# A change to a kernel

A Trainium2 kernel in Tile. Each change is traced through the code before it is run; then its result is given, and at the end why.

## The inputs

From the reference program:

~~~python
D_MODEL = 1024
BATCH = 1
SEQ = 512
DEPTH = 2
N_META = 16
HEAD_DIM = 64
D_MIX = D_MODEL
GROUP_W = D_MIX // 4
N_HEADS = GROUP_W // HEAD_DIM
D_FF = 4 * D_MODEL
RET_CHUNK = 64
GLA_CHUNK = 16
ROPE_BASE = 10000.0
RWKV_DECAY_RANK = 64
RWKV_A_RANK = 64
RWKV_V_RANK = 32
RWKV_G_RANK = 160
S5_CH = 16
S5_GROUPS = GROUP_W // S5_CH
S5_STATE = 64
NORM_EPS = 1e-6
RWKV_LN_EPS = 64e-5
RET_COLS = 4 * GROUP_W
HGRN_COLS = 4 * GROUP_W
RWKV_SPLITS = (GROUP_W, GROUP_W, GROUP_W, RWKV_DECAY_RANK, RWKV_A_RANK, RWKV_G_RANK)
RWKV_COLS = sum(RWKV_SPLITS)
S5_COLS = GROUP_W
N_IN = RET_COLS + HGRN_COLS + RWKV_COLS + S5_COLS
kernel_name = 'hybrid_parallel_heads_ret_hgrn2_rwkv7_s5'
_first_inputs = setup_inputs
_narrow_inputs = setup_inputs
~~~

The reference program's inputs, by name, type and shape:

~~~text
x: float32 [1, 512, 1024]
meta_tokens: float32 [16, 1024]
norm_mix_g: float32 [2, 1024]
w_in: float32 [2, 1024, 3360]
hgrn_lb_logits: float32 [2, 256]
hgrn_norm_g: float32 [2, 64]
rwkv_mu: float32 [2, 1056]
rwkv_w0: float32 [2, 256]
rwkv_w_up: float32 [2, 64, 256]
rwkv_a0: float32 [2, 256]
rwkv_a_up: float32 [2, 64, 256]
rwkv_g_up: float32 [2, 160, 256]
rwkv_k_k: float32 [2, 256]
rwkv_k_a: float32 [2, 256]
rwkv_r_k: float32 [2, 4, 64]
rwkv_ln_w: float32 [2, 256]
rwkv_ln_b: float32 [2, 256]
rwkv_v0: float32 [1, 256]
rwkv_v_down: float32 [1, 256, 32]
rwkv_v_up: float32 [1, 32, 256]
s5_a_re: float32 [2, 16, 64]
s5_a_im: float32 [2, 16, 64]
s5_log_dt: float32 [2, 16]
s5_b_re: float32 [2, 16, 64, 16]
s5_b_im: float32 [2, 16, 64, 16]
s5_c_re: float32 [2, 16, 16, 64]
s5_c_im: float32 [2, 16, 16, 64]
s5_d: float32 [2, 256]
s5_glu_w: float32 [2, 256, 256]
s5_glu_b: float32 [2, 256]
w_out: float32 [2, 1024, 1024]
norm_ffn_g: float32 [2, 1024]
w_ffn_up: float32 [2, 1024, 4096]
w_ffn_down: float32 [2, 4096, 1024]
norm_f_g: float32 [1024]
~~~

## The kernel

This version passes the check below. Parts that the changes do not touch are left out, as marked.

~~~python
import math, contextlib, numpy as np
import concourse.bass as bass
import concourse.tile as tile
from concourse import mybir
F32=mybir.dt.float32; F32R=mybir.dt.float32r; U8=mybir.dt.uint8; I32=mybir.dt.int32
AF=mybir.ActivationFunctionType; ALU=mybir.AluOpType
T=528; NM=16; PADT=48; TP=576
def consts():
    c={}
    c['ident']=np.eye(128,dtype=np.float32)
    c['onesb']=np.kron(np.eye(2),np.ones((64,64))).astype(np.float32)
    s=np.arange(64)
    rho=(s[:,None]<=s[None,:]); al=(s[:,None]<s[None,:])
    c['gmask']=np.tile(np.concatenate([rho,al],1),(2,1)).astype(np.float32)
    m1=(s[:,None]//32==s[None,:]//32)&(s[:,None]%32<16)&(s[None,:]%32>=16)
    c['m1']=np.tile(m1,(2,1)).astype(np.float32)
    rows=np.arange(12)
    c['dmask']=np.repeat((rows[:,None]//4==np.arange(3)[None,:]),64,1).astype(np.float32)
    f=np.arange(128); w=np.arange(64)
    c['hmask']=np.stack([(f[:,None]//(2*m)==w[None,:]//m)&((f[:,None]//m)%2==0) for m in (1,2,4,8,16,32)],1).astype(np.float32)
    c['causal']=(f[:,None]<=f[None,:]).astype(np.float32)
    half=32
# ... lines 23 to 29 left out
    c['cs']=np.stack([cs,sn],1).astype(f32)
    g=np.ones((128,3,8)); e=np.ones((128,3,8))
    for si,(t0,C,L) in enumerate(LSEGS):
        for u in range(2*C):
            for h in range(2):
                p=-(t0+L*(u%C)+np.arange(L)+1.0)*lg[2*(u//C)+h]
                g[:L,si,2*u+h]=np.exp(p); e[:L,si,2*u+h]=64e-6*np.exp(2*p)
    c['gtab']=g.astype(f32); c['etab']=e.astype(f32)
    c['ind']=np.stack([((rows[:,None]%4)//2==a)&(rows[:,None]%2==f[None,:]//64) for a in range(2)],1).astype(np.float32)
    return c
SEGS=((0,3),(3,6),(6,9))
C05=float(np.float32(math.exp(-0.5)))
class Env:
    pass
import heapq, collections
STEP=1; WARM=6500.0; LEAST=3200.0; SWITCH=.092; KEEP=1.5; WCOLS=256; WCOST=.112; WSAFE=.4; FLB=2; NPRE=3; TURNS=10; NPS=[3,3,1,1]
class _Engine:
    def __init__(s,eng,name,sched): s.eng=eng; s.name=name; s.sched=sched
    def __getattr__(s,op):
        f=getattr(s.eng,op)
        def g(*a,**k): s.sched.record(s.name,op,f,a,k)
        return g
class _Op:
    __slots__=("e","op","f","a","k","deps","pre","cost","succ","ready","cols","nbytes","chain","label","pri","order","mode","at")
TICK=10.24/3
def _box(x):
    sh=x.tensor.shape; st=[1]*len(sh)
    for i in range(len(sh)-2,-1,-1): st[i]=st[i+1]*sh[i+1]
    o=x.offset; dims=[(s,n) for s,n in x.ap if n>1 and s]
    hi=o+sum(s*(n-1) for s,n in dims)
    lo=[]; r=o
    for s in st: lo.append(r//s); r%=s
    up=list(lo)
    for s,n in dims:
        d=next((i for i in range(len(st)) if s%st[i]==0 and sh[i]>1),None)
        if d is None or up[d]+s//st[d]*(n-1)>=sh[d]: return (o,hi,None)
        up[d]+=s//st[d]*(n-1)
    return (o,hi,tuple(zip(lo,up)))
def _meet(a,b):
    if a[0]>b[1] or b[0]>a[1]: return False
    if a[2] is None or b[2] is None: return True
    return all(p<=w and v<=q for (p,q),(v,w) in zip(a[2],b[2]))
def _within(a,b):
    if a==b: return True
    if a[2] is None or b[2] is None: return False
    return all(v<=p and q<=w for (p,q),(v,w) in zip(a[2],b[2]))
class Sched:
    def __init__(s,tc):
        s.tc=tc; nc=s.nc=tc.nc
        s.clk={n:.57 for n in ("tensor","vector","scalar","gpsimd","sync")}; s.queue=(.57,0.0); s.recent=[]; s.tiling=(None,None); s.bank={}; s.tag={}; s.idle=None
        s.prev={}; s.tags={}; s.psum=set(); s.done={}; s.label=''; s.pri=None; s.after=set()
        s.start()
        for n in s.clk: setattr(s,n,_Engine(getattr(nc,n),n,s))
    def __getattr__(s,n): return getattr(s.nc,n)
    def start(s): s.ops=[]; s.wr={}; s.rd={}; s.users={}; s.first={}
    def tile(s,pool,pn,shape,dt,name,tag,bufs,psum=False):
        x=pool.tile(shape,dt,name=name,tag=tag,bufs=bufs)
        n=x.tensor.name
        if psum: s.psum.add(n); s.bank[n]=x; s.tag[n]=tag
        s.tags.setdefault((pn,tag),(bufs,[]))[1].append(n)
        return x
    def record(s,e,op,f,a,k):
        o=_Op(); o.e=e; o.op=op; o.mode=o.at=None; o.f=f; o.a=a; o.k=k; o.succ=[]; o.cols=o.nbytes=0; o.ready=0.0; o.chain=None; o.label=s.label; o.pri=s.pri
        if s.pri is not None: s.pri+=1
        out=k["out"] if "out" in k else a[0]
        ins=[x for x in list(a)+list(k.values()) if hasattr(x,"tensor") and x is not out]
        n=1
        for d in out.shape[1:]: n*=d
        price(o,out,ins,n)
        i=len(s.ops); deps=set()
        if op=="matmul":
            t=(out.tensor.name,out.offset)
            if k.get("start"): s.first[t]=i
            else: o.chain=s.first.get(t)
        if op=="matmul" and not k.get("start") or op=="copy_predicated": ins.append(out)
        for x,w in [(y,0) for y in ins]+[(out,1)]:
            t=x.tensor.name
            b=(0,1<<40,((0,1<<40),)) if t in s.psum else _box(x)
            W=s.wr.setdefault(t,[]); R=s.rd.setdefault(t,[])
            for c,j in W:
                if j!=i and _meet(b,c): deps.add(j)
            if w:
                for c,j in R:
                    if j!=i and _meet(b,c): deps.add(j)
                s.wr[t]=[(c,j) for c,j in W if not _within(c,b)]+[(b,i)]
                s.rd[t]=[(c,j) for c,j in R if j==i or not _within(c,b)]
            else: R.append((b,i))
            u=s.users.setdefault(t,[])
            if not u or u[-1]!=i: u.append(i)
            o.ready=max(o.ready,s.done.get(t,0.0))
        o.deps=deps; o.order=s.after-deps; s.ops.append(o)
    def run(s,key,back=False):
        ops=s.ops; N=len(ops)
        clk={e:0.0 for e in s.clk} if back else dict(s.clk); hw,dma=(0.0,0.0) if back else s.queue; mode,place=s.tiling; recent=collections.deque(s.recent); act=sum(x for _,x in recent); idle=[0]*N
        ready={e:[] for e in clk}; late={e:[] for e in clk}
        left=[len(o.succ if back else o.pre) for o in ops]; at=[0.0 if back else o.ready for o in ops]; T=[0.0]*N; Z=[0.0]*N
        push=heapq.heappush; pop=heapq.heappop
        for i,o in enumerate(ops):
            if not left[i]: push(late[o.e],(at[i],i))
        for _ in ops:
            t=1e18
            for x in clk:
                p=late[x]; r=ready[x]
                while p and p[0][0]<=clk[x]:
                    i=pop(p)[1]; push(r,(key[i],i))
                u=clk[x] if r else p[0][0] if p else 1e18
                if u<t: t=u; e=x
            p=late[e]; r=ready[e]
            while p and p[0][0]<=t:
                i=pop(p)[1]; push(r,(key[i],i))
            if e!="tensor" or back: i=pop(r)[1]; o=ops[i]; c=o.cost
            else:
                x=r[0]
                if ops[x[1]].mode!=mode:
                    y=min((y for y in r if y[0]<x[0]+KEEP and ops[y[1]].mode==mode),default=None)
                    if y is not None: x=y
                if x is r[0]: pop(r)
                else: r.remove(x); heapq.heapify(r)
                i=x[1]; o=ops[i]; c=o.cost
                if s.idle is not None:
                    p=clk[e]; n=0
                    while n<32:
                        while recent and recent[0][0]<p-TICK: act-=recent.popleft()[1]
                        if p+WCOST<=t:
                            if act<WARM: recent.append((p,WCOLS)); act+=WCOLS; n+=1
                            p+=WCOST
                            continue
                        while recent and recent[0][0]<t-TICK: act-=recent.popleft()[1]
                        if act>=LEAST: break
                        recent.append((t,WCOLS)); act+=WCOLS; n+=1; t+=WCOST; p=t
                    idle[i]=n
                    if n: mode=(128,128)
                if o.mode!=mode: c+=SWITCH
                elif o.at is not None and o.at!=place: c=c/2+.006
                mode=o.mode; place=o.at
                recent.append((t,o.cols)); act+=o.cols
            T[i]=t
            if o.nbytes:
                clk[e]=t+.06
                if back: hw=max(hw,t)+max(o.cost,o.nbytes/360e3); z=hw+.65
                else: hw=max(hw,t)+o.cost; z=dma=max(dma,hw+(.784 if e=="scalar" else .65))+o.nbytes/360e3
            else:
                z=clk[e]=t+c
            Z[i]=z
            for j,l in (o.pre if back else o.succ):
                if z+l>at[j]: at[j]=z+l
                left[j]-=1
                if not left[j]: push(late[ops[j].e],(at[j],j))
        return T,Z,(clk,(hw,dma),(mode,place),list(recent),idle)
    def flush(s,turns=0):
        ops=s.ops
        last={}
        for (pn,tag),(bufs,names) in s.tags.items(): last.setdefault(pn,[]).extend(names[-bufs:])
        for (pn,tag),(bufs,names) in s.tags.items():
            for q,t in enumerate(names):
                if t not in s.users: continue
                if q>=bufs: before=[names[q-bufs]]
                else: before=last.get(pn-1,[]) if isinstance(pn,int) else []
                mine=set(s.users[t]); old=set(i for x in before for i in s.users.get(x,[])); at=max([s.done.get(x,0.0) for x in before],default=0.0)
                for i in s.users[t]:
                    if not ops[i].deps&mine: ops[i].deps|=old; ops[i].ready=max(ops[i].ready,at)
        for o in ops: o.pre=[(j,lat(ops[j],o)) for j in o.deps]+[(j,-1e9) for j in o.order]
        for i,o in enumerate(ops):
            for j,l in o.pre: ops[j].succ.append((i,l))
        chain=lambda x: [o.pri-1e9 if o.pri is not None else x[i if o.chain is None else o.chain] for i,o in enumerate(ops)]
        best=None; key=list(range(len(ops)))
        def attempt(key,n):
            nonlocal best
            for it in range(n):
                if it: key=chain([-z for z in s.run([-z for z in Z],True)[1]])
                T,Z,state=s.run(key); m=max(Z)
                if best is None or m<max(best[1]): best=T,Z,state
        attempt(key,1)
        if turns:
            best=None; attempt(chain([-z for z in s.run([-z for z in s.run(key)[1]],True)[1]]),turns)
        T,Z,(s.clk,s.queue,s.tiling,s.recent,idle)=best
        for t in s.users: s.done[t]=max(Z[i] for i in s.users[t])
        for k,i in s.keep_warm(T,idle):
            if k is None: o=ops[i]; e=o.e; x=o.f(*o.a,**o.k)
            else: e="tensor"; x=s.nc.tensor.matmul(s.bank[k][:,:WCOLS],s.idle[:,:128],s.idle[:,:WCOLS],start=True,stop=True)
            if e in s.prev: s.tc.add_manual_dep(x.ins,s.prev[e].ins.name,mybir.DependencyInfo(mybir.DependencyClass.NoSync,mybir.DependencyReason.DATA),reason="order")
            s.prev[e]=x
        s.start()
    def keep_warm(s,T,idle):
        ops=s.ops; order=sorted((t,i) for i,t in enumerate(T))
        first={}
        for t,i in order:
            o=ops[i]
            if o.e=="tensor":
                n=(o.k["out"] if "out" in o.k else o.a[0]).tensor.name
                if n not in first: first[n]=t
        free={}
        for (pn,tag),(bufs,names) in s.tags.items():
            if names[0] not in s.psum: continue
            for q,n in enumerate(names):
                if n in first:
                    old=names[q-bufs] if q>=bufs else None
                    free[n]=0.0 if old is None else s.done.get(old,0.0)
        by={}
        for n in free: by.setdefault(s.tag[n],[]).append((first[n],n))
        for x in by.values(): x.sort()
        out=[]; at=dict.fromkeys(by,0)
        for t,i in order:
            if idle[i]:
                for g,x in by.items():
                    while at[g]<len(x) and x[at[g]][0]<t: at[g]+=1
                f,n=min(((free[x[at[g]][1]],x[at[g]][1]) for g,x in by.items() if at[g]<len(x)),default=(1e9,None))
                p=t-WCOST*idle[i]
                for _ in range(idle[i]):
                    if f+WSAFE<=p: out.append((n,i))
                    p+=WCOST
            out.append((None,i))
        return out
AFTER={"vector":.07,"scalar":.05,"tensor":.165,"gpsimd":.0}
WAIT={"vector":.034,"scalar":.035,"tensor":.054,"gpsimd":.079,"sync":.02}
def lat(p,c):
    if p.nbytes: return .92
    if p.e=="tensor" and c.e=="tensor": return 0.0
    return AFTER[p.e]+(.104 if p.e==c.e=="vector" else .092 if p.e==c.e=="scalar" else WAIT[c.e])
def price(o,out,ins,n):
    e=o.e; op=o.op; d=lambda x: math.prod(x.shape[1:])
    if op=="dma_start":
        flat=all(all(p[0]==q[0]*q[1] for p,q in zip(x.ap[1:],x.ap[2:])) for x in (out,ins[0]))
        o.nbytes=4*n*out.shape[0]; o.cost=.457 if flat or out.shape[0]<64 and out.space!=ins[0].space else .63; return
    if e=="tensor":
        up=lambda x: 32 if x<=32 else 64 if x<=64 else 128
        start=lambda x: x.offset//math.prod(x.tensor.shape[1:])
        K=ins[0].shape[0]; M=out.shape[0]; o.mode=(up(K),up(M)); o.at=(start(ins[0]),start(out)) if min(o.mode)<128 else None
        w=.0045+M/1200.0
        if op=="transpose": o.cols=n*K/128.0; o.cost=w
        elif ins[0].dtype==F32R: o.cols=n*K/128.0; o.cost=max(w,n/2250.0+.004)
        else: o.cols=2*n*K/128.0; o.cost=max(2*w,n/600.0+.003)
        return
    ps=any(str(x.space).endswith(bass.MemoryType.PSUM) for x in ins)
    n=max([n]+[d(x) for x in ins])
    if e=="vector":
        if op=="tensor_tensor_scan": o.cost=.06+n*.00213
        elif op=="copy_predicated": o.cost=.06+n*.00143
        elif op=="reciprocal": o.cost=.11+n*.0063
        elif op in ("tensor_scalar","tensor_copy"): o.cost=.115+n*(.00104 if ps else .0006)
        else: o.cost=.135+n*.00103 if ps else .1+n*.00112
    elif e=="scalar": o.cost=.14+n*.00084+.06*(len(ins)>1)
    elif op=="memset": o.cost=.06+n*.00083
    elif o.k.get("op")==ALU.pow: o.cost=.19+.2035*n
    elif op=="tensor_copy": o.cost=.4+n*.00065
    else: o.cost=.37+n*(.00157 if o.k.get("op")==ALU.subtract else .00205)
def c4(x):
    return x.rearrange("p a (c t) -> p a c t",t=64)
def fl2(x):
    return x.rearrange("p u t -> p (u t)")
def fl(x):
    return x.rearrange("p a c t -> p a (c t)")
def head_rsqrt(E,tag,sq,k,nm,mx,t,u):
# ... lines 283 to 285 left out
    for c in range(k):
        for a in range(2):
            nc.tensor.matmul(p[:,c,a],sq[:,a,64*c:64*c+64],E.onesb[:,0::64],start=True,stop=True)
    nc.vector.tensor_scalar(out=t,in0=p.rearrange("p c a h -> p (c a h)"),scalar1=mx,scalar2=None,op0=ALU.max)
    nc.gpsimd.tensor_tensor(out=t,in0=t,in1=E.mhalf[0:64,0:4*k],op=ALU.pow)
    yield
# ... lines 292 to 296 left out
    for a in range(2):
        q=E.ps([128,64*k],f"hq{a}"+nm,tag)
        nc.tensor.matmul(q,E.ind[:4*k,a],u.rearrange("p c t -> p (c t)"),start=True,stop=True)
        r.append(q)
    return r
def tm_norm(E,po,P,eps,nm,center,tg,scale=1.0/64):
# ... lines 303 to 319 left out
def back(E,tag,xs,pt,n,nm):
    t=E.ps([128,n],f"bk{pt}{tag}{nm}",tag)
    for e,P,x in xs:
        E.nc.tensor.transpose(t[:,e:e+P],x[:P,128*pt:128*pt+128],E.ident[:P,:P])
    return t
LSEGS=((0,1,16),(16,2,128),(272,2,128))
def units(x,L):
    return x.rearrange("p a (c t) -> p (a c) t",t=L)
def tmajor(E,tag,src,L,nm):
    U=src.shape[1]
    p=E.ps([L,U,128],"tm"+nm,tag)
    for u in range(U): E.nc.tensor.transpose(p[:,u],src[:,u],E.ident)
    return p
def lin_attn(E,tag,sg,si,AT,Q,K,v,ds,tot,S,scale,eps,tk,tx,ty):
# ... lines 334 to 338 left out
    xf=x.rearrange("p u h d -> p (u h) d")
    if ds is not None:
        nc.gpsimd.tensor_tensor(out=xf,in0=v.rearrange("p u (h d) -> p (u h) d",h=2),in1=ds.unsqueeze(2).to_broadcast([L,2*U,64]),op=ALU.mult)
    yield
    p=E.ps([128,U,64],"kv"+sg,tag)
    for u in range(U):
        if si==2 and u%2: continue
        for hp in range(2):
            q=slice(64*hp,64*hp+64)
            mm(p[q,u],kt[:,u,q],v[:,u,q],start=True,stop=True)
    pv=p.rearrange("p (a c) d -> p a c d",a=2)
    for hp in range(2):
        q=slice(64*hp,64*hp+64)
        if si==0: nc.scalar.copy(S[q,0,:,hp],pv[q,:,0])
        else:
            for c in range(2 if si==1 else 1):
                if tot is None: TT(out=S[q,i0+c+1,:,hp],in0=S[q,i0+c,:,hp],in1=pv[q,:,c],op=ALU.add)
                else:
                    for a in range(2):
# ... lines 358 to 363 left out
    pf=po.rearrange("p u h d -> p (u h) d")
    if ds is None: nc.scalar.copy(xf,pf)
    else: TT(out=xf,in0=pf,in1=xf,op=ALU.add)
    vv=E.sb([128,2*U],"nv"+sg,"nv"+sg[0],1)[:L]
# ... lines 368 to 376 left out
def gated(E,tag,sg,si,x,g,out):
    nc=E.nc
    t0,C,L=LSEGS[si]; U=2*C
    g_,gz=g
    nc.scalar.activation(g_,gz,AF.Tanh,scale=0.5)
    nc.vector.scalar_tensor_tensor(out=g_,in0=g_,scalar=1.0,in1=gz,op0=ALU.add,op1=ALU.mult)
    p=E.ps([128,2,C*L],"bk"+sg,tag)
    for u in range(U): nc.tensor.transpose(p[:,u//C,L*(u%C):L*(u%C)+L],x[:,u].rearrange("p h d -> p (h d)"),E.ident[:L,:L])
    for a in range(2): out(a,t0,C*L,p[:,a],g_[:,a])
    yield
def states(E,tag,sg,S,k):
    if S is None:
        S=E.sb([128,k+1,2,64],f"S{sg}",tag)
        E.nc.gpsimd.memset(S[:,0],0.0)
    else: E.nc.scalar.copy(S[:,0],S[:,k])
    return S
def hgrn(E,load,par,out,layer,tag="hg"):
    nc=E.nc
    TT=nc.vector.tensor_tensor; STT=nc.vector.scalar_tensor_tensor; TS=nc.vector.tensor_scalar; ACT=nc.scalar.activation
    mm=nc.tensor.matmul
    S=E.sb([128,4,2,2,64],f"Sh{layer}","Sh"); nc.gpsimd.memset(S,0.0)
    A={}; Bd={}
# ... lines 399 to 401 left out
    for si,(t0,C,L) in enumerate(LSEGS):
# ... lines 403 to 406 left out
        Q=load("q",si,"h0"); f_=load("f",si,"h1"); v=load("i",si,"h2")
# ... lines 408 to 414 left out
        F=f_
# ... lines 416 to 418 left out
        QK=st("QK","h4")
        nc.gpsimd.tensor_tensor(out=QK,in0=Q,in1=K,op=ALU.mult)
        TT(out=Q,in0=Q,in1=F,op=ALU.mult)
        AT=A[L]; B=Bd[L]
# ... lines 423 to 425 left out
        def bd(m):
            for hp in range(2):
                q=slice(64*hp,64*hp+64)
                nc.scalar.copy(B[q,:,hp].rearrange("p u (b t) -> p u b t",t=m),Qu.rearrange("p u (b z t) -> p u b z t",z=2,t=m)[q,:,:,1])
# ... lines 430 to 432 left out
        while m<L:
            half=m==64; R=64 if half else L; nb=L//(2*m)
            if li: bd(m); yield
            P=E.ps([R,2*U,L//2],f"lv{m}{sg}",tag)
# ... lines 437 to 442 left out
            N=2*n//(2*m)
# ... lines 444 to 457 left out
        def fin(si=si,sg=sg,x=x,n=n):
            yield
            g=(E.sb([128,2,n],"g"+sg,"h1"),load("g",si,"h3"))
            yield from gated(E,tag,sg,si,x,g,lambda a,t0,w,o,g: out(a,t0,w,o,par['ng'],g))
        if si==0: first=fin()
        else:
            if si==1: yield from first
            yield from fin()
def ret(E,load,cs,out,layer,tag="mx"):
    nc=E.nc
    TT=nc.vector.tensor_tensor; STT=nc.vector.scalar_tensor_tensor; ACT=nc.scalar.activation
    mm=nc.tensor.matmul
    S=E.sb([128,4,2,2,64],f"Sr{layer}","s6"); nc.gpsimd.memset(S,0.0)
    for si,(t0,C,L) in enumerate(LSEGS):
# ... lines 472 to 478 left out
        for nm,ta,tb_ in (("q","s1","s2"),("k","s3","s10")):
            qk.append((load(nm,si,ta),load(nm+"s",si,tb_)))
        yield
        vt=E.sb([128,U,128],"tv"+sg,"s8")[:L]
# ... lines 483 to 487 left out
        Q,K=units(qk[0][0],L),units(qk[1][0],L)
        AT=E.sb([L,U,2,L],"AT"+sg,"s5")
        yield
        for u in range(U):
            P=[E.ps([L,L],f"rs{hp}{u}{sg}",tag) for hp in range(2)]
# ... lines 493 to 500 left out
def rwkv(E,load,par,wts,out,layer,vfirst,tag="rw"):
    nc=E.nc
    TT=nc.vector.tensor_tensor; STT=nc.vector.scalar_tensor_tensor; TS=nc.vector.tensor_scalar; ACT=nc.scalar.activation
    mm=nc.tensor.matmul; V=nc.vector
    c3=lambda x:x.rearrange("p a (c t) -> p (a c) t",t=64)
    def dims(i):
        c0,c1=SEGS[i]
        k=c1-c0; sg=f"L{layer}c{c0}"
        def st(shape,nm,tg=None,bufs=1): return E.sb(shape,f"{nm}_{sg}",tg or "R"+nm,bufs)
        return c0,k,64*k,64*c0,sg,4*k,2*k,st
    at=dict(early=0,rest=0,main=0,fin=0); X_={}; Y_={}
    def early():
        for sn in range(len(SEGS)):
# ... lines 514 to 537 left out
            W=st([128,2*k,65],"W")
# ... lines 539 to 549 left out
    def main():
        Zs=None
        for sn in range(len(SEGS)):
# ... lines 553 to 559 left out
            wl=st([128,2*k,1],"wl"); nc.gpsimd.tensor_copy(wl,W[:,:,64:65])
            for hp,q in enumerate(ha):
                STT(out=rv[q,:,1+hp,:],in0=c3(kk)[q],scalar=-1.0,in1=W[q,:,0:64],op0=ALU.mult,op1=ALU.mult)
                TT(out=bv[q,:,hp,:],in0=c3(aa)[q],in1=Wi[q],op=ALU.mult)
            TT(out=rav[:,:,:,0,:],in0=c4(r),in1=W[:,:,1:65].rearrange("p (a c) t -> p a c t",a=2),op=ALU.mult)
            TT(out=kx,in0=kx,in1=g_,op=ALU.mult)
            for hp,q in enumerate(ha): TT(out=bv[q,:,1-hp,:],in0=c3(kx)[q],in1=Wi[q],op=ALU.mult)
            yield
            Gm=st([128,k,4,128],"Gm")
            Gh=Gm.rearrange("p c (a h) t -> p c a h t",h=2)
            Gf=Gm.rearrange("p c h t -> p (c h) t")
            for pt in range(2):
                G=[E.ps([128,k,128],f"G{hp}{pt}{sg}",tag) for hp in range(2)]
# ... lines 573 to 578 left out
            sa=E.scr[layer][c0//3]; sd=E.sd
            for hp,q in enumerate(ha): nc.sync.dma_start(sa[:,hp::2],Gf[q,hp::2,64:128])
            X=st([4*nb,16,16],"X")
            for b in range(4):
# ... lines 583 to 588 left out
            if layer>0:
# ... lines 590 to 604 left out
                TT(out=zv,in0=vf,in1=zv,op=ALU.add)
            for hp,q in enumerate(ha): nc.scalar.copy(rv[q,:,2-hp,:],c3(zv)[q])
            bo=st([128,2,n],"bo")
            for p in range(2):
# ... lines 609 to 657 left out
            A1=st([128,H,64],"A1"); X1=st([128,H,64],"X1"); E2=st([128,H,64],"E2")
            for hp,q in enumerate(ha):
                TT(out=A1[q],in0=Gf[q,hp::2,64:128],in1=E.m1[q].unsqueeze(1).to_broadcast([64,H,64]),op=ALU.mult)
            yield
            Uu=st([128,H,64],"Uu","Rbkp"); Tat=st([128,H,64],"Tat")
            def each(nm,w,x,y):
                px=E.ps([128,H,w],nm+sg,tag)
                for j in range(nb): mm(px[ha[j%2],j//2],x(ha[j%2],j),y(ha[j%2],j//2),start=True,stop=True)
                return px
            nc.scalar.copy(X1,each("px",64,lambda q,j: A1[q,j//2],lambda q,j: Dm[q,j]))
            yield
            DX=st([128,H,32],"DX","Ru"); lo=[slice(64*hp,64*hp+32) for hp in range(2)]; hi=[slice(64*hp+32,64*hp+64) for hp in range(2)]
# ... lines 670 to 687 left out
            for c in range(k):
                S=E.ps([128,2,64],f"S{c}{sg}",tag)
                for pt in range(2):
                    for q in ha: mm(S[q,pt],Tat[q,2*c+pt],Zs[q,c,pt],start=True,stop=True)
                for hp,q in enumerate(ha): TT(out=tav[q,c,:,64*hp:64*hp+64],in0=S[q],in1=Uu[q,2*c:2*c+2],op=ALU.add)
                yield
                zp=E.ps([128,2,64],f"zp{c}{sg}",tag)
# ... lines 695 to 708 left out
                if r0 or c==k-1:
                    P=r0+64
                    xs.append((64*(c+1)-P,P,tm_norm(E,[x[:P] for x in po],P,64e-5,f"rw{c}{sg}",True,tag)))
                yield
            Y_[sn]=(xs,bo); at["main"]=sn+1
    def fin():
        for sn in range(len(SEGS)):
            nc.label=f'rf{sn}'
            c0,k,n,o0,sg,nb,H,st=dims(sn)
# ... lines 718 to 736 left out
def dve_exp(nc,out,x,w):
    V=nc.vector
    k,r,ki=w
    V.tensor_scalar(out=r,in0=x,scalar1=-87.0,scalar2=88.0,op0=ALU.max,op1=ALU.min)
    V.tensor_scalar(out=k,in0=r,scalar1=LOG2E,scalar2=12582912.0,op0=ALU.mult,op1=ALU.add)
    V.tensor_scalar(out=k,in0=k,scalar1=12582912.0,scalar2=None,op0=ALU.subtract)
# ... lines 743 to 751 left out
def dve_sincos(nc,s,c,x,w):
    V=nc.vector
# ... lines 754 to 756 left out
    P=2*math.pi
# ... lines 758 to 775 left out
def cmul(V,or_,oi,ar,ai,br,bi,t):
    V[0].tensor_tensor(out=or_,in0=ar,in1=br,op=ALU.mult)
    V[0].tensor_tensor(out=t[0],in0=ai,in1=bi,op=ALU.mult)
    V[1].tensor_tensor(out=oi,in0=ar,in1=bi,op=ALU.mult)
    V[1].tensor_tensor(out=t[1],in0=ai,in1=br,op=ALU.mult)
    V[0].tensor_tensor(out=or_,in0=or_,in1=t[0],op=ALU.subtract)
    V[1].tensor_tensor(out=oi,in0=oi,in1=t[1],op=ALU.add)
NCH=132
def s5_small(E,sb,lre,lim,ldt):
    nc=E.nc; V=nc.vector
    def st(nm,dt=F32): return sb([128,16],"s5"+nm,"s5"+nm,1,dt)
    TT=lambda o,a,b,op: V.tensor_tensor(out=o,in0=a,in1=b,op=op)
# ... lines 788 to 803 left out
    for j in range(9):
        c2,s2=(ph,mag) if j==0 else (st(f"c2{j}"),st(f"s2{j}"))
        V.scalar_tensor_tensor(out=s2,in0=s,scalar=2.0,in1=c,op0=ALU.mult,op1=ALU.mult)
        TT(c2,c,c,ALU.mult); TT(t0,s,s,ALU.mult); TT(c2,c2,t0,ALU.subtract)
        us.append((c2,s2)); c,s=c2,s2
    return dict(a=(ar,ai),z=(zr,zi),m4=m4,u4=us[2:])
HG=4
MATS=(("CT",[128,2,4,2,64],"s5"),("WN",[128,2,4,2,64],"s6"),("M1",[128,4,2,64],"s7"),("P",[128,2,4,132],"s8"))
def s5_mats(E,sb,sm,bc,l,hf,tag="mx"):
# ... lines 813 to 815 left out
    def st(nm,sh,tg): return sb(sh,nm+sg,tg)
    sh=[128,HG,16]
    tm_=st("tm",[128,2,HG,16],"s0"); t=(tm_[:,0],tm_[:,1])
    W=[st("Wr",[128,HG,7,16],"s1"),st("Wi",[128,HG,7,16],"s2")]
    for x in W: G.memset(x[:,:,4:],0.0)
    br,bi,cr,ci=[bc[:,i,bs] for i in range(4)]
    B=lambda x: x[:,sl].unsqueeze(2).to_broadcast(sh)
# ... lines 823 to 832 left out
    C=[st("Cr",[128,HG,4,16],"s3"),st("Ci",[128,HG,4,16],"s10")]
# ... lines 834 to 838 left out
    CT=st("CT",[128,2,HG,2,64],"s5"); WN=st("WN",[128,2,HG,2,64],"s6"); M1=st("M1",[128,HG,2,64],"s7")
# ... lines 840 to 858 left out
    H=st("H",[64,HG,2,16],"s11"); nc.scalar.copy(H.rearrange("p g a c -> p g (a c)"),p)
# ... lines 860 to 864 left out
    P=st("P",[128,2,HG,NCH],"s8")
    G.memset(P[:,0,:,0:1],1.0); G.memset(P[:,1,:,0:1],0.0)
    tb=st("tb",[128,2,HG,64],"s11")
    b=1; j=0
    while b<NCH:
        w=min(b,NCH-b)
        u=[x[:,sl].unsqueeze(2).to_broadcast([128,HG,w]) for x in sm['u4'][j]]
        cmul(M_,P[:,0,:,b:b+w],P[:,1,:,b:b+w],P[:,0,:,:w],P[:,1,:,:w],u[0],u[1],[tb[:,0,:,:w],tb[:,1,:,:w]])
# ... lines 873 to 875 left out
def s5(E,sm,bc,par,wts,out,l,mats=None,tag="mx"):
    nc=E.nc; V=nc.vector; mm=nc.tensor.matmul; ACT=nc.scalar.activation; G=nc.gpsimd
    TT=V.tensor_tensor; STT=V.scalar_tensor_tensor
    du=E.s5d[l]
    for hf in range(2):
        sg=f"s{l}{hf}"; nc.label=f"s5{hf}"
        sl=slice(8*l+HG*hf,8*l+HG*hf+HG); bs=slice(HG*hf,HG*hf+HG)
        def st(nm,sh,tg): return E.sb(sh,nm+sg,tg)
        if mats is None: CT,WN,M1,P=yield from s5_mats(E,E.sb,sm,bc,l,hf)
        else:
            CT,WN,M1,P=[st(nm,sh,tg) for nm,sh,tg in MATS]
            for x,y in zip((CT,WN,M1,P),mats[hf]): nc.sync.dma_start(x,y)
        yield
        U=st("U",[128,HG,NCH],"s10")
# ... lines 890 to 893 left out
        M=lambda x,gt: x[:,gt].rearrange("p a c -> p (a c)")
        I=[st("Ir",[128,HG,NCH],"s11"),st("Ii",[128,HG,NCH],"s12")]
# ... lines 896 to 902 left out
        J=[st("Jr",[128,HG,NCH],"s1"),st("Ji",[128,HG,NCH],"s2")]; t=st("tt",[128,HG,NCH],"s3")
# ... lines 904 to 910 left out
        Y=I
# ... lines 912 to 914 left out
        X=[st("Xr",[128,HG,NCH+1],"s1"),st("Xi",[128,HG,NCH+1],"s2")]
# ... lines 916 to 958 left out
D=1024; KT=8; FF=4096
_PCOLS={}
def _layout():
    off=0
    for l in range(2):
        for nm,w in (("nmg",8),("nfg",8),("mu",9),("w0",2),("a0",2),("k_k",2),("k_a",2),("r_k",2),("ln_w",2),("ln_b",2),("v0",2),("lbl",2),("ng",1),("d",2),("glub",2)):
            _PCOLS[nm,l]=(off,w); off+=w
    _PCOLS["fg",0]=(off,8); off+=8
    return off
NPAR=_layout()
def _pack_params(I,np):
    P=np.zeros((128,NPAR),np.float32)
    cols=lambda v:v.reshape(-1,128).T
    def put(nm,l,a):
        o,w=_PCOLS[nm,l]; P[:a.shape[0],o:o+a.shape[1]]=a
    for l in range(2):
# ... lines 975 to 981 left out
        put("ng",l,np.tile(I['hgrn_norm_g'][l],2).reshape(128,1))
    put("fg",0,cols(I['norm_f_g']))
    return P
_CC={}
def _pack_consts(np):
    c=consts(); off=0; parts=[]
    for nm in c:
        if nm=="cs": continue
        a=c[nm]; w=int(np.prod(a.shape[1:]))
        _CC[nm]=(off,a.shape); off+=w
        b=np.zeros((128,w),np.float32); b[:a.shape[0]]=a.reshape(a.shape[0],w)
        parts.append(b)
    return np.ascontiguousarray(np.concatenate(parts,1))
def _inputs(I,np):
    I={k:np.asarray(v) for k,v in I.items()}
    A={}
# ... lines 998 to 1022 left out
    A['s5b']=bc.reshape(128,4,2,128).transpose(2,0,1,3).reshape(2,128,512)
    return {k:np.ascontiguousarray(v) for k,v in A.items()}
PROJ="wa k r v s hq hf hi g0 g1 rq rk rv hg rg".split()
WORD=[[[int(z) for z in x] for x in y.split()] for y in "6 02 4,6 02 4".split(",")]
FIRST=3
def _tiles():
    at=dict(wa=2816,k=2304,v=2560,r=2048,g0=2944,s=3104,hq=1024,hf=1280,hi=1536,hg=1792,rq=0,rk=256,rv=512,rg=768)
    return [at[n]+128*i for n in PROJ if n!="g1" for i in range(1 if n in ("wa","g0") else 2)]
HALF=((0,272),(272,528))
RWP=dict(wa=(6,1,128),k=(2,2,128),v=(4,2,128),r=(0,2,128),g0=(7,1,128),g1=(8,1,32))
def build(tc,A,o_ap):
    nc=Sched(tc)
    V=nc.vector; ACT=nc.scalar.activation; mm=nc.tensor.matmul
    TT=V.tensor_tensor; STT=V.scalar_tensor_tensor; TS=V.tensor_scalar
    E=Env(); E.nc=nc
    with tc.tile_pool(name="kp",bufs=1) as kp, tc.tile_pool(name="ps",bufs=1,space=bass.MemoryType.PSUM) as pp:
        np_=[0]; nps=dict(zip(("hv","rw","hg","mx"),NPS))
        def ps(shape,nm,tag):
            t=nc.tile(pp,'ps',[128,512],F32,nm,tag,nps[tag],True)
            n=1
            for s in shape[1:]: n*=s
            v=t[:shape[0],:n]
            if len(shape)==3: v=v.rearrange("p (a b) -> p a b",a=shape[1])
            if len(shape)==4: v=v.rearrange("p (a b c) -> p a b c",a=shape[1],b=shape[2])
            return v
        E.ps=ps
        def keep(shape,nm,tag=None,bufs=1,dt=F32): return nc.tile(kp,'kp',shape,dt,nm,tag or nm,bufs)
        def pooled(pool):
            np_[0]+=1; q=np_[0]; return lambda shape,nm,tag,bufs=1,dt=F32: nc.tile(pool,q,shape,dt,nm,tag,bufs)
        class Weights:
            def __init__(s,jobs,n):
                s.p=[(src[:,4*i:4*i+4],m) for src,m in jobs for i in range(src.shape[1]//4)]
                s.at_={}; s.raw={}; s.hl={}; s.at=0; s.n=0
                for j in range(n): s.load(j)
            def load(s,j):
                if j<len(s.p):
                    src,m=s.p[j]
                    s.at_[j]=len(nc.ops); s.raw[j]=keep([128,4,m],f"wr{j}","wraw",3)
                    nc.sync.dma_start(s.raw[j],src)
            def ahead(s):
                j=s.n; s.n+=1
                if j<len(s.p):
                    m=s.p[j][1]; raw=s.raw.pop(j)
                    if j<len(s.p)-8: hi=keep([128,4,m],f"wh{j}","whi",3,F32R); lo=keep([128,4,m],f"wl{j}","wlo",3,F32R)
                    else: hi,lo=[x[:,:4*m].rearrange("p (a m) -> p a m",a=4) for x in pair(f"w{j}","x")]
                    ACT(hi,raw,AF.Copy)
                    V.tensor_tensor(out=lo,in0=raw,in1=hi.bitcast(F32),op=ALU.subtract)
                    s.hl[j]=(hi,lo)
                    if j: s.load(j+2)
            def take(s,n=2):
                while s.n<s.at+3: s.ahead()
                j=s.at; s.at+=n
                return j
        def heavy(w,xs,n0,n1,nm,m=128,order=range(8),step=STEP,last=False):
            q=ps([m,n1-n0],"p"+nm,"hv")
            order=list(order)
            for i,k in enumerate(order):
                if w+i//4>=WS.n: WS.ahead()
                xh,xl=xs[k]; hi,lo=WS.hl[w+k//4]; j=k%4
                mm(q,hi[:,j],xh[:,n0:n1],start=i==0,stop=False)
                mm(q,hi[:,j],xl[:,n0:n1],start=False,stop=False)
                mm(q,lo[:,j],xh[:,n0:n1],start=False,stop=i==len(order)-1)
                if last and i%4==3: WS.hl.pop(w+i//4); WS.ahead()
                if step and i%step==step-1: yield
            return q
        def part(w,i,xs,ks,n0,n1,nm,last):
            q=ps([128,n1-n0],"p"+nm,"hv")
            for j,k0 in enumerate(ks):
                hi,lo=WS.hl[w+j]
                for k in range(2):
                    xh,xl=xs[k0+k]; c=2*k+i
                    mm(q,hi[:,c],xh[:,n0:n1],start=j+k==0,stop=False)
                    mm(q,hi[:,c],xl[:,n0:n1],start=False,stop=False)
                    mm(q,lo[:,c],xh[:,n0:n1],start=False,stop=j+1==len(ks) and k==1)
                    if last and k==1: WS.hl.pop(w+j); WS.ahead()
            return q
        def together(*g):
            g=[[x,None,''] for x in g]
            while g:
                for x in list(g):
                    while x[1] is None or x[1]():
                        nc.label=x[2]
                        try: x[1]=next(x[0])
                        except StopIteration: g.remove(x); break
                        x[2]=nc.label
        def now(g):
            while True:
                try: next(g)
                except StopIteration as e: return e.value
        def split(src,hi,lo,scale=None,eng=None):
            if scale is None:
                ACT(hi,src,AF.Copy)
                (eng or V).tensor_tensor(out=lo,in0=src,in1=hi.bitcast(F32),op=ALU.subtract)
            else:
                ACT(hi,src,AF.Copy,scale=scale)
                STT(out=lo,in0=src,scalar=scale,in1=hi.bitcast(F32),op0=ALU.mult,op1=ALU.subtract)
        def pair(nm,tag,pool=None):
            return tuple(nc.tile(pool or kp,'p'+tag,[128,T],F32R,f"x{s}{nm}",tag+s,8) for s in "hl")
        class Stat:
            def __init__(s,nm,sb,t0=0,t1=T):
                s.nm=nm; s.acc=None; s.sb=sb; s.n=0; s.t0=t0; s.w=t1-t0
                s.bs=88 if s.w==T else 128; s.nb=s.w//s.bs; s.tg="" if s.w>256 else str(t0)
            def add(s,x):
                q=s.sb([128,s.w],f"sq{s.nm}",f"sq{s.tg}",2); s.n+=1
                if s.nm=="n0" and s.n%2==0: nc.gpsimd.tensor_tensor(out=q,in0=x,in1=x,op=ALU.mult)
                else: ACT(q,x,AF.Square)
                if s.acc is None: s.acc=q
                else:
                    a=s.sb([128,s.w],f"sa{s.nm}",f"sa{s.tg}",2)
                    TT(out=a,in0=s.acc,in1=q,op=ALU.add); s.acc=a
# ... lines 1133 to 1150 left out
        def pc(nm,l):
            o,w=_PCOLS[nm,l]; return par[:,o:o+w]
# ... lines 1153 to 1155 left out
        E.scr=[[nc.dram_tensor(f"sa{l}{i}",[64,12,64],F32,kind="Internal").ap() for i in range(3)] for l in range(2)]
        E.sd=nc.dram_tensor("sd",[2,12,64,64],F32,kind="Internal").ap()
        E.s5d=[[nc.dram_tensor(f"s5d{l}{i}",[256,4,NCH],F32,kind="Internal").ap() for i in range(2)] for l in range(2)]
        E.zd=[]
        for l in range(2):
            d={}
            for nm,m,w in [("wa",128,1),("k",128,2),("v",128,2),("r",128,2),("g0",128,1),("g1",32,1)]+[("h"+c,128,2) for c in "qfig"]+[("r"+c,128,2) for c in ("q","k","v","g","qs","ks")]:
                d[nm]=nc.dram_tensor(f"zd{nm}{l}",[m,w,T],F32,kind="Internal").ap()
# ... lines 1164 to 1172 left out
        hD=nc.dram_tensor("hD",[D,T],F32,kind="Internal").ap()
        X=[]
        with tc.tile_pool(name="ip",bufs=1) as ip:
# ... lines 1176 to 1196 left out
        def drv(nm,l,src,a,b):
            o,w=_PCOLS[src,l]
            t=keep([128,w],f"{nm}{l}"); TS(out=t,in0=par[:,o:o+w],scalar1=a,scalar2=b,op0=ALU.mult,op1=ALU.add)
            return t
# ... lines 1201 to 1228 left out
        for l in range(2):
            O=[None]*KT
            with contextlib.ExitStack() as es:
                mps=contextlib.ExitStack()
                mp=mps.enter_context(tc.tile_pool(name=f"mp{l}",bufs=1))
# ... lines 1234 to 1238 left out
                def zs(w,nm):
                    zn[0]+=1
                    return early([128,w],nm,f"hh{zn[0]%2}")
                def proj(dst,m=128,perm=False):
                    w=WS.take()
                    for (n0,n1) in HALF:
                        p=yield from heavy(w,X,n0,n1,f"i{l}_{w}_{m}_{n0}",m,last=n0>0)
                        if perm:
                            TT(out=dst[:,:,n0//4:n1//4],in0=p.rearrange("p (n s) -> p s n",s=4),in1=rstd[:m,n0:n1].rearrange("p (n s) -> p s n",s=4),op=ALU.mult)
                        else:
                            if l==0 and w<2*NPRE: nc.scalar.copy(dst[:,n0:n1],p); p=dst[:,n0:n1]
                            V.tensor_tensor(out=dst[:,n0:n1],in0=p,in1=rstd[:m,n0:n1],op=ALU.mult)
# ... lines 1251 to 1253 left out
                def shifted(nm,a,mi,m=128):
                    t=zs(1+T,f"zs{l}{mi}")
                    nc.gpsimd.memset(t[:m,0:1],0.0)
                    yield from proj(t[:m,1:],m)
                    d=early([128,T],f"zl{l}{mi}","hh2")
                    ACT(d[:m],t[:m,:T],AF.Copy,scale=rp[l]['mu'][:m,mi:mi+1])
                    STT(out=d[:m],in0=t[:m,1:],scalar=rp[l]['omu'][:m,mi:mi+1],in1=d[:m],op0=ALU.mult,op1=ALU.add)
                    nc.sync.dma_start(zd[nm][:,a],d[:m])
                def loader(zd_,pre):
                    def load(nm,c0,tg,two=1,m=128):
                        k=3; n=64*k; o0=64*c0
                        t=sb([m,2,k,64] if two else [m,n],f"{pre}{nm}{l}c{c0}",tg)
                        v=fl(t) if two else t
                        lead=max(PADT-o0,0)
                        if lead: nc.gpsimd.memset(v[:,:,:lead] if two else v[:,:lead],0.0)
                        src=zd_[nm][:,:,o0+lead-PADT:o0+n-PADT]
                        nc.sync.dma_start(v[:,:,lead:] if two else v[:,lead:],src if two else src[:,0])
                        return t
                    return load
                def lload(pre):
                    def load(nm,si,tg):
                        t0,C,L=LSEGS[si]
                        t=sb([128,2,C*L],f"{pre}{nm}z{l}c{si}",tg)
                        nc.sync.dma_start(t,zd[pre+nm][:,:,t0:t0+C*L])
                        return t
                    return load
                def seg(o0,n):
                    a=max(PADT-o0,0)
                    return a, o0+a-PADT, n-a
                def odst(kt):
                    if O[kt] is None: O[kt]=pair(f"o{l}{kt}","x")
                    return O[kt]
                OF={}; sn=[0]
                EARLY={4:336,5:336,2:272,3:272}
                def stage(kt,t0,w):
                    if t0>=EARLY.get(kt,0):
                        sn[0]+=1
                        return sb([128,256],f"of{l}s{sn[0]}",f"ofr{kt//2}")[:,:w]
                    if kt not in OF: OF[kt]=early([128,T],f"of{l}{kt}",f"hh{kt+2}")
                    return OF[kt][:,t0:t0+w]
                def put(kt,f,t0,w):
                    def do():
                        oh,ol=odst(kt)
                        split(f,oh[:,t0:t0+w],ol[:,t0:t0+w],eng=nc.gpsimd)
                    do()
                def out_rw(pt,o0,n,s2,pg):
                    a,t0,w=seg(o0,n)
                    f=stage(4+pt,t0,w)
                    TT(out=f,in0=s2[:,a:a+w],in1=pg[:,a:a+w],op=ALU.mult)
                    put(4+pt,f,t0,w)
                def mk_out(k0):
                    def out_m(pt,t0,w,o,sc,g):
                        f=stage(k0+pt,t0,w)
                        STT(out=f,in0=o,scalar=sc,in1=g,op0=ALU.mult,op1=ALU.mult)
                        put(k0+pt,f,t0,w)
                    return out_m
                def out_s5(pt,q,y):
                    STT(out=q,in0=q,scalar=1.0,in1=y,op0=ALU.add,op1=ALU.mult)
                    v=q.rearrange("p (t n) -> p t n",t=4)
                    oh,ol=odst(6+pt)
                    oh=oh.rearrange("p (n t) -> p t n",t=4); ol=ol.rearrange("p (n t) -> p t n",t=4)
                    ACT(oh,v,AF.Copy,scale=.25)
                    STT(out=ol,in0=v,scalar=.25,in1=oh.bitcast(F32),op0=ALU.mult,op1=ALU.subtract)
                done=set()
                def g_proj(names):
                    for nm in names:
# ... lines 1320 to 1334 left out
                        done.add(nm)
                def ld(pre): return loader({k[len(pre):]:v for k,v in zd.items() if k.startswith(pre)},pre)
                def s5_all():
                    bc=None
                    if l==0:
                        bc=early([128,4,8,16],f"bc{l}","hh3"); nc.after={WS.at_[14]}; nc.sync.dma_start(bc,A['s5b'][l].rearrange("p (i g c) -> p i g c",i=4,g=8)); nc.after=set()
                    wts['glu']=A['glu'][l]
                    yield from s5(E,E.sm5,bc,sp[l],wts,out_s5,l,E.s5m if l else None)
                    done.add("S5")
# ... lines 1344 to 1359 left out
                def wout(g,each=None):
                    nc.label=f'wo{g[0]}'
                    for u in range(4):
                        w=WS.take(len(g))
                        for i in range(2):
                            m=2*u+i
                            for (n0,n1) in halves:
                                p=part(w,i,O,g,n0,n1,f"o{l}_{g[0]}_{m}_{n0}",last=i==1 and n1==T)
                                TT(out=h[m][:,n0:n1],in0=p,in1=h[m][:,n0:n1],op=ALU.add)
                            if each: each(m)
                for g in WORD[l][:-1]: wout(g)
                mps.close()
                fp=es.enter_context(tc.tile_pool(name=f"fp{l}",bufs=1))
# ... lines 1373 to 1375 left out
                def x2(m):
                    X2.append(pair(f"f{l}{m}","y",fp))
                    split(h[m][:,t0:],X2[m][0][:,t0:],X2[m][1][:,t0:],scale=pc("nfg",l)[:,m:m+1])
                    st2.add(h[m][:,t0:])
                wout(WORD[l][-1],x2)
                r2=st2.rstd(squared=True)
                def mats1():
                    bc=sb([128,4,8,16],"bc1","bc"); nc.sync.dma_start(bc,A['s5b'][1].rearrange("p (i g c) -> p i g c",i=4,g=8))
                    E.s5m=[]
                    for hf in range(2):
                        ts=yield from s5_mats(E,sb,E.sm5,bc,1,hf)
                        d=[nc.dram_tensor(f"s5m{nm}{hf}",sh,F32,kind="Internal").ap() for nm,sh,tg in MATS]
                        for x,y in zip(d,ts): nc.sync.dma_start(x,y)
                        E.s5m.append(d)
                side=mats1() if l==0 else iter(())
                def final(i):
                    n0,n1=ends[i]
                    rstd=st3[i].rstd(r=sb([128,T],f"rl{i}","rl",2))
                    for k in range(0,KT,2):
                        t_=sb([128,2,n1-n0],f"out{k}{i}","out",4)
                        for j in range(2):
                            STT(out=t_[:,j],in0=h[k+j][:,n0:n1],scalar=pc("fg",0)[:,k+j:k+j+1],in1=rstd[:,n0:n1],op0=ALU.mult,op1=ALU.mult)
                        nc.sync.dma_start(o_ap[128*k:128*k+256,n0-NM:n1-NM].rearrange("(a p) t -> p a t",a=2),t_)
# ... lines 1399 to 1401 left out
                for b in range(4):
# ... lines 1403 to 1417 left out
                    G=[[(m,halves)] for m in range(KT)]
# ... lines 1419 to 1441 left out
                X=Xn
                if l:
                    nc.flush()
def kernel(**inputs):
# ... lines 1446 to 1450 left out
    A=_inputs(inputs,_np)
    nc=_bacc.Bacc("TRN2",target_bir_lowering=False,num_devices=1)
    arrays={}; aps={}
    for n,a in A.items():
        arrays[f"in_{n}"]=a
        aps[n]=nc.dram_tensor(f"in_{n}",a.shape,_mybir.dt.from_np(a.dtype),kind="ExternalInput").ap()
    o=nc.dram_tensor("out_0",(D,T-NM),_mybir.dt.float32,kind="ExternalOutput").ap()
# ... lines 1458 to 1463 left out
~~~

## The check

Each version is built for the chip and then run in the instruction-level simulator with its race detector on. The run must end, and the outputs must be finite and agree with the reference within bounds. A version can fail by a data race, a semaphore race, a deadlock, NaN or inf, wrong values, a read of memory that it has not written, or a refusal by the build. The simulator fills memory that was never written with NaN and refuses most reads of bytes that still belong to an earlier tile. Tile gives a tile its slot at its first write; tiles of one tag take their slots in the order in which the code first writes them, while other ready work may be reordered; a deadlock over slots is found when the kernel is built.

## Change 1, to the kernel above

~~~diff
--- before.py
+++ after.py
@@ -42,7 +42,7 @@
 class Env:
     pass
 import heapq, collections
-STEP=1; WARM=6500.0; LEAST=3200.0; SWITCH=.092; KEEP=1.5; WCOLS=256; WCOST=.112; WSAFE=.4; FLB=2; NPRE=3; TURNS=10; NPS=[3,3,1,1]
+STEP=1; WARM=6500.0; LEAST=3500.0; SWITCH=.1; DRAIN=.05; KEEP=3.0; WCOLS=256; WCOST=.112; WSAFE=.4; FLB=2; NPRE=3; TURNS=10; NPS=[3,3,1,1]
 class _Engine:
     def __init__(s,eng,name,sched): s.eng=eng; s.name=name; s.sched=sched
     def __getattr__(s,op):
@@ -143,24 +143,27 @@
                 if ops[x[1]].mode!=mode:
                     y=min((y for y in r if y[0]<x[0]+KEEP and ops[y[1]].mode==mode),default=None)
                     if y is not None: x=y
+                o=ops[x[1]]
+                if o.at is not None and o.mode==mode and o.at==place:
+                    y=min((y for y in r if y[0]<x[0]+KEEP and ops[y[1]].mode==mode and ops[y[1]].at!=place),default=None)
+                    if y is not None: x=y
                 if x is r[0]: pop(r)
                 else: r.remove(x); heapq.heapify(r)
                 i=x[1]; o=ops[i]; c=o.cost
+                if o.mode!=mode: c+=SWITCH+(DRAIN if place is not None else 0.0)
                 if s.idle is not None:
-                    p=clk[e]; n=0
+                    p=clk[e]; n=0; w=WCOLS*max(o.mode[0],64)/128.0; d=WCOST if o.at is None else WCOST/2+.002
                     while n<32:
                         while recent and recent[0][0]<p-TICK: act-=recent.popleft()[1]
-                        if p+WCOST<=t:
-                            if act<WARM: recent.append((p,WCOLS)); act+=WCOLS; n+=1
-                            p+=WCOST
+                        if p+d<=t:
+                            if act<WARM: recent.append((p,w)); act+=w; n+=1
+                            p+=d
                             continue
                         while recent and recent[0][0]<t-TICK: act-=recent.popleft()[1]
                         if act>=LEAST: break
-                        recent.append((t,WCOLS)); act+=WCOLS; n+=1; t+=WCOST; p=t
+                        recent.append((t,w)); act+=w; n+=1; t+=d; p=t
                     idle[i]=n
-                    if n: mode=(128,128)
-                if o.mode!=mode: c+=SWITCH
-                elif o.at is not None and o.at!=place: c=c/2+.006
+                if o.mode==mode and o.at is not None and o.at!=place: c=c/2+.006
                 mode=o.mode; place=o.at
                 recent.append((t,o.cols)); act+=o.cols
             T[i]=t
@@ -206,7 +209,9 @@
         for t in s.users: s.done[t]=max(Z[i] for i in s.users[t])
         for k,i in s.keep_warm(T,idle):
             if k is None: o=ops[i]; e=o.e; x=o.f(*o.a,**o.k)
-            else: e="tensor"; x=s.nc.tensor.matmul(s.bank[k][:,:WCOLS],s.idle[:,:128],s.idle[:,:WCOLS],start=True,stop=True)
+            else:
+                K,M=i[0]; e="tensor"; p=K*(i[1]%(128//K)); q=M*(i[1]%(128//M))
+                x=s.nc.tensor.matmul(s.bank[k][q:q+M,:WCOLS],s.idle[p:p+K,:M],s.idle[p:p+K,:WCOLS],start=True,stop=True)
             if e in s.prev: s.tc.add_manual_dep(x.ins,s.prev[e].ins.name,mybir.DependencyInfo(mybir.DependencyClass.NoSync,mybir.DependencyReason.DATA),reason="order")
             s.prev[e]=x
         s.start()
@@ -234,10 +239,10 @@
                 for g,x in by.items():
                     while at[g]<len(x) and x[at[g]][0]<t: at[g]+=1
                 f,n=min(((free[x[at[g]][1]],x[at[g]][1]) for g,x in by.items() if at[g]<len(x)),default=(1e9,None))
-                p=t-WCOST*idle[i]
-                for _ in range(idle[i]):
-                    if f+WSAFE<=p: out.append((n,i))
-                    p+=WCOST
+                m=ops[i].mode; d=WCOST if ops[i].at is None else WCOST/2+.002; p=t-d*idle[i]; m=(max(m[0],64),max(m[1],64))
+                for j in range(idle[i]):
+                    if f+WSAFE<=p: out.append((n,(m,j)))
+                    p+=d
             out.append((None,i))
         return out
 AFTER={"vector":.07,"scalar":.05,"tensor":.165,"gpsimd":.0}
~~~

### Trace

**Step 1. The hunks in order.**
- Constants: `LEAST` 3200→3500, `SWITCH` .092→.1, new `DRAIN=.05`, `KEEP` 1.5→3.0. No memory is touched.
- `run`: a second choice among ready TensorE ops by `at!=place`, the mode cost moved before the idle loop, and filler width `w` and time `d` taken from the op's mode. This changes issue order and `idle[i]`.
- `flush`: a filler matmul now uses rows `p:p+K` of `s.idle` and partitions `q:q+M` of `s.bank[k]`, columns 0 to 255. It was 128×128 before.
- `keep_warm`: a filler entry is `(n,(m,j))`, with `m` the next op's mode raised to at least 64.

**Step 2. Does the new choice break the heap or a dependency?** `x` stays an element of `r`, and every element of `r` was pushed only after `left[j]` reached 0, so any choice is legal. If `y` is the heap head, `x is r[0]` holds and `pop(r)` removes it; otherwise `remove` and `heapify` follow. `o` is read again by `i=x[1]; o=ops[i]`. This closes: only the order among ready ops moves.

**Step 3. Are the new names defined?** `DRAIN` is a module constant. `o.mode[0]` is read only under `e=="tensor"`, where `price` sets `o.mode`. In `keep_warm`, `ops[i].mode` stands under `if idle[i]`, and `idle` is set only in the TensorE branch. In `flush`, `i` is `((K,M),j)` exactly when `k` is not None; when no bank is found, `f=1e9` prevents the append. This closes.

**Step 4. Can a filler overwrite live data?** The bank is the next tile whose first use is not before `t`, by `while at[g]<len(x) and x[at[g]][0]<t`. No real accumulation has begun in it, and the first real matmul issues later on the same queue. A filler's `start=True` sets bits on its columns, but a real group begins with its own `start`. The choice of tile per tag still follows first use, so fillers take no slot ahead of an earlier tile of that tag. This closes for slots and accumulation.

**Step 5. Which shapes can a filler take?** `up` gives 32, 64 or 128 and the maximum raises 32 to 64, so `(K,M)` is one of four pairs.
- (128,128): p=0, q=0 for every j, as before.
- (128,64): p=0; q=0,64,0,... These are column tiles only.
- (64,64): p=0,64,0,... and q=0,64,0,... These are diagonal tiles.
- (64,128): p=0,64,0,... since 128//64=2; q=0 always since 128//128=1.

Operand ranges fit: p+K≤128, q+M≤128, 256 fp32 columns are 1024 bytes of a 2048-byte bank, and the 32/64/96 start rule is met. `s.idle` was already read over all 128 rows and 256 columns by the old filler.

**Step 6. Does the (64,64) diagonal collide?** j=0 writes partitions 0–63, j=1 writes 64–127 of the same bank. The Trainium skill's PSUM page says collisions are measured on one bank × 32-partition quadrant, while AWS's wording there forbids different row tiles in one bank altogether. The printed `mm(S[q,pt],Tat[q,2*c+pt],Zs[q,c,pt],...)` uses the same diagonal placement into one bank for both heads. Quadrants 0–1 and 2–3 are disjoint, so on the measured rule this closes.

**Step 7. Does (64,128) occur, and does it collide?** Printed ops with this raised mode include:
- `back`: `transpose(t[:,e:e+P],x[:P,...],E.ident[:P,:P])` with P=64 has K=64, M=128.
- `head_rsqrt`: `mm(q,E.ind[:4*k,a],...)` with k=3 has K=12→32, M=128, raised to (64,128). It depends on a GpSimd `pow` priced at .19+.2035·12, about 2.6 µs, a likely place for TensorE to wait.
- `gated` with L=16: K=16→32, M=128, the same.

For such an op the filler time is `d`=.112/2+.002=.058 µs. Take `idle[i]`=4 and one bank n free early:
- j=0: rows 0–63, output partitions 0–127 of n, columns 0–255.
- j=1: rows 64–127, the same output.
- j=2: rows 0–63, the same output.
- j=3, the last: rows 64–127, the same output.

All entries carry the same `n`, since it is chosen once before `for j in range(idle[i])`. The test `f+WSAFE<=p` can drop only leading entries, so neighbours in j remain adjacent.

**Step 8. Does anything order those neighbours?** `flush` adds `mybir.DependencyClass.NoSync` between successive ops of one engine, which fixes issue order and no wait. Tile gives two TensorE instructions on one bank queue order only, which does not suffice across row tiles. The TensorE page of the Trainium skill has matmuls of different row groups running concurrently, starts about 4 ns apart. The `d` of half `WCOST` counts on precisely that overlap. So j=0 and j=1 write the same four quadrants and the same 256 columns of one bank at once. The PSUM page says two TensorE writes from different row tiles of one tiling mode into one bank × quadrant raise a collision. Two of the kernel's own K=64 products give each head its own bank: `G=[E.ps([128,k,128],f"G{hp}{pt}{sg}",tag) for hp in range(2)]` and `P=[E.ps([L,L],f"rs{hp}{u}{sg}",tag) for hp in range(2)]`. Here nothing closes the suspicion.

**Step 9. Was this present before?** The old filler used all 128 rows (`s.idle[:,:128]`), a single row tile, so two fillers never ran as different row tiles. The hazard is new.

**Step 10. Are the narrow fillers legal?** `s.idle`'s dtype is left out; `WCOST` for 256 columns matches the one-pass F32R price. The PSUM page remarks that float32r matmuls force all column groups, which sits badly with an output starting at partition 64. The printed F32R products write from partition 0. Whether the builder refuses this cannot be settled from the printed lines; it remains a second risk, at build time.

**Step 11. Left-out lines.** Parts of `head_rsqrt`, `tm_norm`, `hgrn`, `ret` and `early` are unseen, and actual `idle` counts depend on the whole schedule. Two or more fillers before one (64,128) op are very likely: the loop runs up to 32 times and a wait of 0.2 µs already holds three, provided recent activity is below `WARM` and a bank is free.

**Step 12. Weighing.** Scheduling, indexing and slot order close. The unclosed place is the (64,128) filler: `p` alternates while `q` stays 0, so different row tiles write one bank at once with only queue order between them. That forecasts a PSUM bank conflict, reported as a data race. A build refusal of the offset float32r output ranks second, and a pass is possible if the check does not model row-tile conflicts within TensorE.

Verdict before the run: it fails with a data race (chance of passing: 30 in 100).

### Result

The version failed with a data race.

~~~text
PsumBankConflict: PSUM bank conflict (core 0): PE WRITE(pi0_40_128_272_333) and the earlier PE WRITE(pi0_40_128_272_333) both use PSUM bank 2, partitions 0-31, and nothing orders them: the earlier instruction is PE instruction #1384 and engine PE is only synchronized with PE instructions through #1364. PSUM collision: two Tensor Engine matmuls from different row tiles (stationary operands at SBUF partitions 0 and 64, tiling mode 64x128) write the same PSUM bank quadrant (partitions 0-127 and 0-127) without ordering. The PE array runs different row tiles of one tiling mode concurrently; on trn2 this is NRT error 1004 (PSUM_COLLISION) at 4 or more fp32 columns per matmul and silently wrong sums at 1-2 columns.
Prior Instruction I-3598 :  PE Matmult out=[dt.float32@pi0_40_128_272_333_set:[[512, 128], [1, 256]]] in=[dt.bfloat16@zero_65_set:[[256, 64], [1, 256]], dt.bfloat16@zero_65_set:[[256, 64], [1, 128]]] start_tensor_calc=True stop_tensor_calc=True tile_size=(64, 128) tile_position=(0, 0) ldweights=False 
Current Instruction I-3599 :  PE Matmult out=[dt.float32@pi0_40_128_272_333_set:[[512, 128], [1, 256]]] in=[dt.bfloat16@zero_65_set+16384:[[256, 64], [1, 256]], dt.bfloat16@zero_65_set+16384:[[256, 64], [1, 128]]] start_tensor_calc=True stop_tensor_calc=True tile_size=(64, 128) tile_position=(64, 0) ldweights=False 
~~~

## Trying a fix

Steps 7 and 8 found it: I-3598 and I-3599 are neighbouring fillers of mode 64x128, at rows 0 and 64, on one tile of bank 2. A repair must give each written column half one row tile, and also match the real matmuls of that tile and mode.

~~~diff
--- before.py
+++ after.py
@@ -211,5 +211,5 @@
             if k is None: o=ops[i]; e=o.e; x=o.f(*o.a,**o.k)
             else:
-                K,M=i[0]; e="tensor"; p=K*(i[1]%(128//K)); q=M*(i[1]%(128//M))
+                (K,M),(q,p)=i; e="tensor"
                 x=s.nc.tensor.matmul(s.bank[k][q:q+M,:WCOLS],s.idle[p:p+K,:M],s.idle[p:p+K,:WCOLS],start=True,stop=True)
             if e in s.prev: s.tc.add_manual_dep(x.ins,s.prev[e].ins.name,mybir.DependencyInfo(mybir.DependencyClass.NoSync,mybir.DependencyReason.DATA),reason="order")
@@ -218,5 +218,5 @@
     def keep_warm(s,T,idle):
         ops=s.ops; order=sorted((t,i) for i,t in enumerate(T))
-        first={}
+        first={}; fit={}
         for t,i in order:
             o=ops[i]
@@ -224,4 +224,5 @@
                 n=(o.k["out"] if "out" in o.k else o.a[0]).tensor.name
                 if n not in first: first[n]=t
+                if o.at is not None: fit.setdefault((n,o.mode),{}).setdefault(o.at[1],o.at[0])
         free={}
         for (pn,tag),(bufs,names) in s.tags.items():
@@ -241,6 +242,7 @@
                 f,n=min(((free[x[at[g]][1]],x[at[g]][1]) for g,x in by.items() if at[g]<len(x)),default=(1e9,None))
                 m=ops[i].mode; d=WCOST if ops[i].at is None else WCOST/2+.002; p=t-d*idle[i]; m=(max(m[0],64),max(m[1],64))
+                c=list((fit.get((n,m)) or {q:q if m[0]<128 else 0 for q in range(0,128,m[1])}).items())
                 for j in range(idle[i]):
-                    if f+WSAFE<=p: out.append((n,(m,j)))
+                    if f+WSAFE<=p: out.append((n,(m,c[j%len(c)])))
                     p+=d
             out.append((None,i))
~~~

Each filler takes a row tile recorded for its tile, mode and output start, or a fixed default, so neither its neighbours nor the first real matmul of that mode differs in rows. Diagonal pairs still alternate. Two risks remain: a conflict between modes of different size, and one between real matmuls that the new order among ready operations brings together. The half time for a 64x128 filler is now optimistic, which affects timing estimates only. Chance of passing: 77 in 100.

The patched version passed the check.

The run confirms that one row tile per bank quadrant satisfies the check; the patched version was not run on a chip. It cures the fault and keeps the diagonal pairs, but gives up row alternation for (64,128). Three phrases need correction. "must give each written column half one row tile": separate banks, or a wait between the two row tiles, would also do. "nor its neighbours": diagonal neighbours differ in rows, on disjoint halves. "timing estimates only": `t+=d` also moves issue order and filler counts. `d` in `run` and `keep_warm` remains to mend.

## Why change 1 failed

The deciding rule stands in the message and on the PSUM and TensorE pages of the Trainium skill: row tiles of one tiling mode run concurrently and may not write one bank quadrant unordered. The earlier filler used all 128 rows, hence one row tile. A chip would be expected to report the pair too: the PSUM page measured error 1004 at four or more columns, here 256; this kernel on a chip is not run.

The trace in hindsight. The trace's forecast was right, by the right cause; steps 7 and 8 decided it. Step 10 is false in "`WCOST` for 256 columns matches the one-pass F32R price". `price` gives 256/2250+.004, about .118, against `WCOST` .112, and the message prints bfloat16 operands, so the float32r doubt falls. The failing version was built and ran to the race, and the patched version still slices the output as `s.bank[k][q:q+M,:WCOLS]`. Step 7's dependence of the `E.ind` product on the `pow`, and its placement in `head_rsqrt`, rest on left-out lines; the message does not name the op behind these fillers. Step 8's second example is unsupported: `ret` has the default tag `mx`, to which `NPS` gives one slot, so unless a left-out call passes another tag its two `P` tiles take the same bank in turn. The `G` example, under `rw` with three slots, stands as to the separate banks; its matmuls are left out. Step 11's estimate of two or more fillers was a guess, now borne out; its "the loop runs up to 32 times" is inexact, since `while n<32` bounds the fillers and not the passes. The diagonal (64,64) case, which step 6 closed on the measured rule, is not the pair reported, and the patched version keeps it as the default.

To carry over. When a change splits TensorE filler matmuls over row tiles, run the row offset and the output bank and partition by hand for consecutive fillers: two row tiles of one tiling mode need separate bank quadrants, most safely separate banks, or a wait or an explicit drain between them, since queue order alone does not keep their PSUM writes apart.
